# A change to a kernel

A Trainium2 kernel in raw Bass. Each change is traced through the code before it is run; then its result is given, and at the end why.

## The inputs

From the reference program:

~~~python
D_MODEL = 1024
BATCH = 1
SEQ = 512
DEPTH = 1
D_MIX = D_MODEL
D_GROUP = D_MIX // 4
HEAD_DIM = 64
N_HEADS = D_GROUP // HEAD_DIM
Q_BLOCK = 128
RWKV_LORA = 32
CONV_WIDTH = 4
LRU_C = 8.0
RMS_EPS = 1e-6
GN_EPS = 64e-5
N_RWKV_SHIFT = 3 * D_GROUP + 2 * RWKV_LORA
N_IN = 14 * D_GROUP + N_HEADS + 2 * RWKV_LORA
DEPTH_2 = 2
GRID_W = 64
CTX_LEN = 256
N_MIXERS = 4
GROUP_W = D_MODEL // N_MIXERS
MIX_W = N_MIXERS * GROUP_W
N_FOURIER = GROUP_W // HEAD_DIM
N_DIFF = GROUP_W // HEAD_DIM
DIFF_QK = HEAD_DIM // 2
DIFF_V = HEAD_DIM
N_NA = GROUP_W // HEAD_DIM
NA_KH_MAX = 8
NA_KW = 16
N_GMLP = GROUP_W // HEAD_DIM
CHUNK = 128
D_FF = 2816
CONV_W = 3
ROPE_BASE = 10000.0
EPS = 1e-6
IN_W = GROUP_W + 3 * GROUP_W + 3 * GROUP_W + 2 * GROUP_W
_drawn_inputs = setup_inputs
def setup_inputs(seed=0):
    out = dict(first_inputs(seed))
    for name, value in second_inputs(seed + 1).items():
        if name != "x":
            out[name + "_2"] = value
    return out
def setup_inputs(seed=0):
    import zlib
    import numpy as np
    out = dict(_drawn_inputs(seed))
    spreads = {}
    factors = {'rwkv_w2': 8.0,
     'rwkv_a0': 4.527,
     'rwkv_a2': 4.866,
     'rwkv_k_k': 4.205,
     'rwkv_k_a': 3.335,
     'rwkv_ln_g': 4.309,
     'rwkv_ln_b': 8.0,
     'lru_b_a': 8.0,
     'lru_b_x': 8.0,
     'g_mix_2': 8.0,
     'g_ffn_2': 6.663,
     'diff_qn_2': 8.0,
     'diff_kn_2': 8.0,
     'diff_lam_2': 8.0,
     'diff_subln_2': 64.0,
     'na_qn_2': 8.0,
     'na_kn_2': 8.0,
     'na_rpb_2': 64.0,
     'gmlp_norm_2': 8.0,
     'gmlp_b_2': 8.0,
     'ffn_conv_b_2': 7.089}
    for name, (base, spread) in spreads.items():
        noise = np.random.default_rng([zlib.crc32(name.encode()), seed]).standard_normal(out[name].shape)
        drawn = base * np.exp(spread * noise) if base else spread * noise
        out[name] = jnp.asarray(drawn.astype(out[name].dtype))
    for name, factor in factors.items():
        out[name] = (out[name] * factor).astype(out[name].dtype)
    return out
~~~

## The kernel

This version passes the check below. Parts that the changes do not touch are left out, as marked.

~~~python
from contextlib import ExitStack
import numpy as np
import concourse.bass as bass
from concourse import mybir
F32 = mybir.dt.float32
F32R = mybir.dt.float32r
ALU = mybir.AluOpType
ACT = mybir.ActivationFunctionType
AX = mybir.AxisListType.X
ds = bass.ds
P = 128
D = 1024
KD = D // P
S = 512
# ... lines 15 to 19 left out
H = 4
HD = 64
R = 32
# ... lines 23 to 27 left out
PAD = 4
RING = 4
CH = 128
LEVELS = 7
DECAY = float(np.exp(-0.5))
HALF = DECAY * CH / 2
FQ, FK, SQ, SK, RR, RK, RV, MISC, LX, GATE = 0, 2, 4, 6, 8, 10, 12, 14, 15, 17
N1F, N1T = 25, 4
ORDER = (LX, LX + 1, MISC, RK, RK + 1, RR, RR + 1, RV, RV + 1, GATE + 6, GATE + 7, FQ, FQ + 1,
# ... lines 37 to 66 left out
MU_COLUMN = {RR: 0, RR + 1: 1, RK: 2, RK + 1: 3, RV: 4, RV + 1: 5, MISC: 6}
# ... lines 68 to 71 left out
MOD_PAIRS = MOD_UNITS // 2
MOD_PASS = (16, 8)
MOD_ROWS = 32
CONST, CONST_FIRST = {}, {}
# ... lines 76 to 83 stand in the diff
        _table[_name] = (_at, _at + _n)
        _at += _n
PRM = {}
_at = 0
for _name, _n in (("norm_g", KD), ("final_g", KD), ("mu", 7), ("w0", 2), ("a0", 2), ("k_k", 2),
                  ("k_a", 2), ("r_k", 2), ("conv_w", 8), ("conv_b", 2), ("b_a", 2), ("b_x", 2),
                  ("lam", 2), ("b_f", 1), ("c", 2 * KD),
                  ("g_mix", 2 * KD), ("g_ffn", 2 * KD), ("b_ada", 2 * 48), ("conv_b2", 2 * 44),
                  ("conv_w2", 2 * 3 * 44), ("subln", 2), ("dqn", 2), ("dkn", 2), ("nqn", 2), ("nkn", 2),
                  ("gmlp_b", 2 * H)):
    PRM[_name] = (_at, _at + _n)
    _at += _n
NPRM = _at
# ... lines 97 to 109 left out
        self.sem = ctx.enter_context(nc.semaphore(name))
        self.n = 0
        self.base = 0
    def up(self, instruction, by=1):
        instruction.then_inc(self.sem, by)
        self.n += by
        return self.n
def start_phase(K):
    for s in K.signals.values():
        s.base = s.n
# ... lines 120 to 141 left out
    K.met.n = goal
    start_phase(K)
def arena(K, ctx, name, shape, dtype=F32):
    K.serial += 1
    return ctx.enter_context(K.nc.sbuf_tensor(f"{name}_{K.serial}", shape, dtype))
def arena_pair(K, ctx, name, shape):
    return arena(K, ctx, name + "_high", shape, F32R), arena(K, ctx, name + "_low", shape, F32R)
# ... lines 149 to 153 left out
def const(K, name, rows=slice(0, P)):
    if name in CONST:
        a, b = CONST[name]
# ... lines 157 to 162 stand in the diff
def row(K, name, first=0, n=G):
    a = ROW[name][0] + first
    return K.rows_first[:, a:a + n] if a < ROWS_FIRST else K.rows[:, a - ROWS_FIRST:a - ROWS_FIRST + n]
# ... lines 166 to 182 left out
def first_norm(K, src, dst, t, rstd, gain):
# ... lines 184 to 186 left out
    def _(act):
# ... lines 188 to 193 left out
        link(act, K.act_step, act.activation(rstd, K.ps[0][:, :], ACT.Ln, bias=K.eps[:, 0:1], scale=1.0 / D))
        rstd_ready.up(act.activation(rstd, rstd, ACT.Exp, scale=-0.5))
        for k in range(KD):
            act.wait_ge(scaled.sem, scaled.base + k + 1)
            high_ready.up(act.copy(dst[0][:, k, :], t[:, k, :]))
# ... lines 199 to 201 left out
    def _(pe):
        pe.wait_ge(K.signals["loaded"].sem, K.signals["loaded"].n)
        pe.wait_ge(added.sem, added.base + 1)
        stat.up(pe.matmul(K.ps[0][:, :], const(K, "ones"), rstd, start=True, stop=True))
# ... lines 206 to 224 left out
def finish_norm(K, src, dst, parts, t, rstd, extra=None):
# ... lines 226 to 272 left out
def split_moving(K, src, dst, w, units=range(KD)):
# ... lines 274 to 284 left out
def split_high(K, act, i, j, guard=True):
# ... lines 286 to 289 left out
    act.copy(K.w_high[:, q % 2], K.ring[:, q % RING]).then_inc(K.high_split.sem, 1)
def split_low(K, dve, i, j):
    q = K.unit + j
    dve.wait_ge(K.high_split.sem, i * RING + (K.high_split.n + j))
    dve.tensor_tensor(K.w_low[:, q % 2], K.ring[:, q % RING], K.w_high[:, q % 2].bitcast(F32),
                      ALU.subtract).then_inc(K.unit_used.sem, 1)
# ... lines 296 to 298 left out
        split_high(K, act, 0, 0, guard=False)
# ... lines 300 to 328 left out
def unit_part(K, pe, q, j, moving, s, pace=None, order=range(KD)):
    bank, a, b = ((j, 0, S), (4 + j, S, S + C))[s]
# ... lines 331 to 336 left out
def project(K, count, with_ctx, evac_main, evac_ctx, moving, waits=None, paired=False, gather=None, beside=None,
            end=True, order=range(KD)):
    main_free, ctx_free, lat_done = (K.signals[n] for n in ("main_free", "ctx_free", "lat_done"))
    square, gathered, added = (K.signals[n] for n in ("square", "gathered", "added"))
    first = K.unit
# ... lines 342 to 427 left out
def softmax_attention(K, items, neg_lam=None, beside=None, dve_beside=None, act_beside=None,
                      end=True, slots=2, follows=None):
    n_comp = len(items[0]["scores"])
    scored, max_ready, exped, weighted, turned_up, turned_out, mixed, put = (K.signals[n] for n in (
        "scored", "max_ready", "exped", "weighted", "turned_up", "turned_out", "mixed", "put"))
# ... lines 433 to 435 left out
    with ExitStack() as ctx:
# ... lines 437 to 488 left out
                tiles = items[t]["tiles"]
# ... lines 490 to 508 left out
        def _(dve):
            def maxima(t):
                kw, bias = items[t]["kw"], items[t]["bias"]
# ... lines 512 to 517 left out
            def combine(t):
                kw = items[t]["kw"]
# ... lines 520 to 543 left out
        def _(act):
            def exponentials(t):
                kw = items[t]["kw"]
                if t >= depth:
                    act.wait_ge(turned_up.sem, turned_up.base + t - depth + 1)
                for c in range(n_comp):
                    act.wait_ge(max_ready.sem, max_ready.base + t * n_comp + c + 1)
                    exped.up(act.activation(probs[:, t % depth, c, 0:kw], score_tile(t, c, 0, kw), ACT.Exp,
                                            bias=neg_max[:, t, c:c + 1], accum_out=row_sum[:, t, c:c + 1]))
            def copy_turned(t):
# ... lines 554 to 556 left out
                kw = items[t]["kw"]
                turned_out.up(act.copy(turned[:, t % 2, 0:kw], turn_tile(t, 0, kw)))
# ... lines 559 to 568 left out
def to_feature_major(K, y, tiles, put):
    turned_up, put_done = K.signals["turned_up"], K.signals["put"]
    @K.block.tensor
    def _(pe):
        for u in range(2):
            for n, m in enumerate(tiles):
                mm = pe.transpose(K.ps[u][:, n * P:n * P + P], y[:, m, u * P:u * P + P], const(K, "ident"))
            turned_up.up(mm)
    @K.block.vector
    def _(dve):
        for u in range(2):
            dve.wait_ge(turned_up.sem, turned_up.base + u + 1)
            put_done.up(put(dve, u, K.ps[u][:, 0:len(tiles) * P]))
# ... lines 582 to 588 stand in the diff
        for t in range(NT):
            kw = (t + 1) * P
# ... lines 591 to 598 stand in the diff
        modulation_pairs(K, pe, t < len(items))
        turn(pe, t)
    def dve_beside(dve, t):
        normalise(dve, t)
# ... lines 603 to 605 left out
def finish_recurrence(K, p, recurrent, small):
    y, spare, v_tok, bonus = recurrent
    stats, stats2 = small(672, NT * H), small(688, NT * H)
# ... lines 609 to 615 left out
    per_head = lambda ap: ap.unsqueeze(2).to_broadcast([P, NT * H, HD])
    per_tile = lambda ap: ap.unsqueeze(1).to_broadcast([P, NT, G])
    centred, squared, normal, y_done, y_turned, lam_ready, lam_exped = (K.signals[n] for n in (
        "centred", "y_squared", "normal", "y_done", "bank_up", "lam_ready", "lam_exped"))
    def turn(pe, t):
        if t in (10, 11):
# ... lines 622 to 624 left out
            for m in range(NT):
                mm = pe.transpose(K.ps[2 + u][:, m * P:m * P + P], y[:, m, u * P:u * P + P], const(K, "ident"))
# ... lines 627 to 632 left out
    def normalise(dve, t):
        if t == 0:
            link(dve, K.dve_step, dve.tensor_reduce(stats, yh, AX, ALU.add))
            link(dve, K.dve_step, dve.tensor_scalar(stats, stats, 1.0 / HD, None, ALU.mult))
            centred.up(dve.tensor_tensor(yh, yh, per_head(stats), ALU.subtract))
        elif t == 2:
            dve.wait_ge(squared.sem, squared.base + 1)
            centred.up(dve.tensor_reduce(stats2, sqh, AX, ALU.add))
        elif t == 4:
# ... lines 642 to 687 left out
def stick_breaking_attention(K, ctx, p, v, out, parts):
    scored, zed, softp, summed, diff, weighed, mixed, put = (K.signals[n] for n in (
        "scored", "exped", "soft", "summed", "prepared", "weighted", "mixed", "put"))
# ... lines 691 to 748 left out
    def _(act):
# ... lines 750 to 779 left out
        split_high(K, act, 0, 0, guard=False)
        act.wait_ge(put.sem, put.base + H)
# ... lines 782 to 784 left out
    def _(dve):
# ... lines 786 to 794 left out
            softp.up(dve.tensor_tensor(part, part, const(K, "strict_t"), ALU.mult))
# ... lines 796 to 806 left out
        def low(n):
            k = TILE_ORDER[n]
            dve.wait_ge(high_ready.sem, high_ready.base + n + 1)
            low_ready.up(dve.tensor_tensor(parts[1][:, k, :], p[:, GATE + k, PAD:], parts[0][:, k, :].bitcast(F32),
                                           ALU.subtract))
# ... lines 812 to 830 left out
        output(H - 1)
        low(7)
    K.unit_used.n += 1
def recur_and_project(K, pairs, p, v, h, scratch, small):
# ... lines 835 to 840 left out
    fox_gate, fox_soft, bonus_up = sig["fox_gate"], sig["fox_soft"], sig["bonus_up"]
# ... lines 842 to 847 left out
    shifted, low = K.mods_by_row[:, 0], K.mods_by_row[:, 1]
    y = nd[:, :, :].rearrange("p i s -> p (i s)").rearrange("p (c f) -> p c f", c=NT)
    lora, u = small(0, G, slice(0, 64)), small(G, G)
    state = small(2 * G, 2 * HD).rearrange("p (i d) -> p i d", i=2)
# ... lines 852 to 858 stand in the diff
    lru_w = scratch[:, 10].rearrange("p (a b) -> p a b", a=4)
    col = lambda first: p[:, first:first + 2, PAD:PAD + S]
    r, k, vv = col(RR), col(RK), col(RV)
    tok = [x[:, :, :].rearrange("p i s -> p (i s)").rearrange("p (c f) -> p c f", c=NT) for x in (t0, t1, t2, cl)]
    a_tok, b_tok, k_tok, v_tok = tok
    heads = [(e, i) for e in range(2) for i in range(2)]
    wide = lambda ap: ap.unsqueeze(1).to_broadcast([P, 2, P])
    flat = lambda ap: ap.rearrange("p e i t -> p (e i t)")
    four = lambda ap: ap.unsqueeze(1).to_broadcast([P, 4, HD])
    M_BANK, T_BANK, W_BANK = (6, 2), (0, 3), (2, 0)
    STEPS = LEVELS - 1
    rooms = [[scratch[:, n] for n in range(7)],
             [scratch[:, n] for n in range(7, 12)] + [p[:, LX + n, PAD:] for n in range(2)]]
# ... lines 872 to 875 left out
    x_mat = [p[:, RV + b, PAD:PAD + 2 * P].rearrange("p (e i t) -> p e i t", e=2, i=2) for b in range(2)]
    halves = (slice(0, HD), slice(HD, P))
    ta_t = shifted.rearrange("p (b i t) -> p b i t", b=2, i=2)
    w1 = low.rearrange("p (b f) -> p b f", b=2)
    row64 = lambda e: slice(64 * e, 64 * e + HD)
    hcol = lambda e, i: slice(i * P + e * HD, i * P + e * HD + HD)
# ... lines 882 to 890 left out
    def first_high(act, n):
# ... lines 892 to 894 left out
        act.copy(K.w_high[:, n % 2], K.ring[:, q % RING]).then_inc(K.high_split.sem, 1)
    def first_low(dve, n):
# ... lines 897 to 899 left out
        dve.tensor_tensor(K.w_low[:, n % 2], K.ring[:, q % RING], K.w_high[:, n % 2].bitcast(F32),
                          ALU.subtract).then_inc(K.unit_used.sem, 1)
# ... lines 902 to 910 left out
    def _(pe):
        filler = [N_STEADY, 0]
        K.pairs_modulated, K.mods_summed, K.mods_copied = 0, sig["mods_summed"], sig["mods_copied"]
# ... lines 914 to 949 left out
        for j in range(N_STEADY):
# ... lines 951 to 973 left out
            if j == 8:
                pe.wait_ge(kk_out.sem, kk_out.base + 3)
                for c in range(NT):
                    for i in range(2):
                        at = c * H + i * 2
# ... lines 979 to 995 left out
        def produce(c):
# ... lines 997 to 1003 left out
            if c % 2:
                pe.wait_ge(t_out[0].sem, t_out[0].base + c // 2 * LEVELS + 1)
# ... lines 1006 to 1009 left out
            for e in range(2):
                rw = row64(e)
                for n, (l, m) in enumerate(((kk, rate), (rate, kk), (k, kk), (k, r), (rate, r))):
                    for i in range(2):
                        at = (n % 2) * 2 * P + i * P
# ... lines 1015 to 1017 left out
        def level_m(g, lev, b):
# ... lines 1019 to 1021 left out
            pe.wait_ge(t_out[b].sem, t_out[b].base + g * LEVELS + lev)
# ... lines 1023 to 1084 left out
        for g in range(NT // 2):
# ... lines 1086 to 1089 left out
            pe.wait_ge(t_out[1].sem, t_out[1].base + g * LEVELS + 1)
# ... lines 1091 to 1097 left out
            for b in range(2):
                pe.wait_ge(t_out[b].sem, t_out[b].base + (g + 1) * LEVELS)
# ... lines 1100 to 1120 left out
    def _(dve):
        def mix(unit):
            rows = slice(0, 64) if unit == MISC else slice(0, P)
# ... lines 1124 to 1145 left out
        def scan_lru():
# ... lines 1147 to 1150 left out
            for i in range(2):
                dve.tensor_tensor_scan(p[:, LX + i, PAD:], la[:, i], lg[:, i], 0.0, ALU.mult, ALU.add)
        def beside(j):
# ... lines 1154 to 1158 left out
            elif ORDER[j] in MU_COLUMN:
# ... lines 1160 to 1169 left out
            if j == 6:
                dve.wait_ge(K.loaded_rest.sem, K.loaded_rest.n)
                dve.wait_ge(act_out.sem, act_out.base + 1)
                link(dve, K.dve_step, dve.tensor_scalar(nd[:, :, :], nd[:, :, :], -DECAY, None, ALU.mult))
                for i in range(2):
                    ins = dve.tensor_tensor_scan(cl[:, i], const(K, "chunk_keep"), nd[:, i], 0.0, ALU.mult, ALU.add)
                link(dve, K.dve_step, ins)
                kk_out.up(dve.tensor_tensor(nd[:, :, :], cl[:, :, :], nd[:, :, :], ALU.subtract))
# ... lines 1178 to 1191 left out
            if j == 3:
                link(dve, K.dve_step, dve.tensor_scalar(gate, gate, prm(K, "b_f", rows=gate_rows), None, ALU.add))
                fox_gate.up(dve.tensor_scalar(gate_abs, gate, -1.0, None, ALU.mult))
# ... lines 1195 to 1201 stand in the diff
                dve.wait_ge(act_out.sem, act_out.base + 2)
                link(dve, K.dve_step, dve.tensor_tensor(kk[:, :, :], kk[:, :, :], t0[:, :, :], ALU.mult))
                link(dve, K.dve_step, dve.tensor_tensor(rate[:, :, :], rate[:, :, :], kk[:, :, :], ALU.mult))
# ... lines 1205 to 1208 left out
            if j in (10, 11):
                for n in (0, 2) if j == 10 else (4, 6):
                    dve.wait_ge(turned_up.sem, turned_up.base + n + 1)
# ... lines 1212 to 1217 stand in the diff
                    dve.tensor_tensor(lru_gate, p[:, LX + i, PAD:], lru_gate, ALU.mult)
        def take_products(c):
            g, b = divmod(c, 2)
# ... lines 1221 to 1226 left out
            for e in range(2):
                for rows in halves:
                    ins = dve.tensor_copy(a_mat[b][rows, 0, e], prod(0, e)[rows, :, rows])
            taken.up(ins)
            for e in range(2):
                dve.tensor_copy(a_mat[b][halves[1], 1, e], prod(0, e)[halves[1], :, halves[0]])
                for rows in halves:
                    mask = const(K, "level0_t")[rows].unsqueeze(1).to_broadcast([HD, 2, HD])
                    ins = dve.tensor_tensor(t_two[b][rows, 0, e], prod(1, e)[rows, :, rows], mask, ALU.mult)
            dve.wait_ge(taken.sem, taken.base + c + 1)
            ins = dve.tensor_tensor(both(t_two[b][:, 1]), both(a_mat[b][:, 0]), four(const(K, "level")[:, 0:HD]), ALU.mult)
            link(dve, K.dve_step, ins)
            for which in range(2):
                dve.tensor_tensor(both(t_two[b][:, which]), both(t_two[b][:, which]), four(const(K, "ident_half")), ALU.add)
            if g == 0:
                dve.memset(t_t[b][halves[1], :, :, 0:HD], 0.0)
            for e in range(2):
                dve.tensor_tensor(ak_t[b][:, e], prod(2, e), wide(const(K, "strict_t")), ALU.mult)
                dve.tensor_tensor(rk_t[b][:, e], prod(3, e), wide(const(K, "incl_t")), ALU.mult)
                ins = dve.tensor_tensor(rb_t[b][:, e], prod(4, e), wide(const(K, "incl_t")), ALU.mult)
                if e == 1:
                    t_out[b].up(ins)
        def add_level(g, lev, b):
# ... lines 1250 to 1256 left out
            if lev == STEPS - 1:
                dve.wait_ge(t_out[b].sem, t_out[b].n)
                for rows in halves:
# ... lines 1260 to 1315 left out
    def _(act):
# ... lines 1317 to 1365 left out
        def beside(j):
            if j == 0:
                lru_softplus()
                sig["conditioned"].up(act.activation(K.cond[:, :, MOD_ROWS - 2:MOD_ROWS],
                                                     prm(K, "c", 0, 2 * KD).rearrange("p (s k) -> p k s", s=2), ACT.Silu))
            elif j == 2:
                low_rank()
            elif j == 3:
                lru_gates()
            elif j == 4:
                lru_rates()
            elif j == 5:
                square_kk()
                decay_gates()
            elif j == 6:
                lru_roots()
            elif j == 7:
                exp_and_log(act)
                act.wait_ge(fox_gate.sem, fox_gate.base + 1)
                for func, scale, bias in ((ACT.Abs, 1.0, 0.0), (ACT.Exp, -1.0, 0.0)):
# ... lines 1386 to 1391 stand in the diff
                    turned_out[1].up(act.copy(tok[n // 2][:, :, P:2 * P],
                                              K.ps[n % 4][:, :].rearrange("p (c f) -> p c f", c=NT)))
        def finish(j):
            act.wait_ge(K.unit_done.sem, done(j))
            to, bank = p[:, ORDER[j], PAD:PAD + S], bank_of(j)[:, :]
            if ORDER[j] >= GATE:
                fill_free.up(act.activation(to, bank, ACT.Silu))
            elif ORDER[j] in (FQ, FQ + 1):
                fill_free.up(act.activation(to, bank, ACT.Identity, scale=HD ** -0.5))
            else:
                fill_free.up(act.copy(to, bank))
# ... lines 1403 to 1407 left out
        for m in range(NT):
# ... lines 1409 to 1412 left out
            tile_out.up(act.copy(v[:, m, :], K.ps[m][:, :]))
# ... lines 1414 to 1419 left out
        for g in range(NT // 2):
# ... lines 1421 to 1424 left out
            for lev in range(1, LEVELS):
                n = g * STEPS + lev - 1
                for b in range(2):
# ... lines 1428 to 1430 left out
                    rows = slice(0, HD if lev == STEPS else P)
                    m_out[b].up(act.copy(flat(m_mat[b][:, 0])[rows], K.ps[M_BANK[b]][rows, 0:2 * P]))
# ... lines 1433 to 1438 left out
    K.unit = K.unit_used.n = FIRST_ENTRIES
    K.high_split.n = N1T + len(ORDER)
# ... lines 1441 to 1443 left out
def modulation_pairs(K, pe, n):
    for _ in range(min(n, MOD_PAIRS - K.pairs_modulated)):
# ... lines 1446 to 1452 left out
        at = MOD_ROWS - 2 - 2 * row_group
# ... lines 1454 to 1477 left out
    first, groups = ((0, MOD_PASS[0]), (MOD_PASS[0], MOD_PASS[1]))[which]
# ... lines 1479 to 1492 left out
        for n, (name, at) in enumerate((("g_mix", KD), ("g_ffn", 4 * KD))):
# ... lines 1494 to 1498 left out
def modulated_norm(K, layer, which, with_ctx, h, t, rstd, sums, gain=None, eps=None, extra=None):
# ... lines 1500 to 1505 left out
    base = K.signals["low_ready"].n
# ... lines 1507 to 1518 left out
    first = jobs[0][0]
# ... lines 1520 to 1548 left out
    first, base = K.unit, K.unit_done.base
# ... lines 1550 to 1557 left out
        for b, tiles in enumerate(counts):
# ... lines 1559 to 1588 left out
        for b, tiles in enumerate(counts):
# ... lines 1590 to 1614 left out
        for b, tiles in enumerate(counts):
# ... lines 1616 to 1634 left out
def differential_attention(K, layer, ctx_out, p, v, y, h, sq, rs):
    items = []
    for tiles, key_tiles, key0 in ((range(NT), range(MT), 0), (range(NT, MT), range(NT, MT), S))[:1 + ctx_out]:
        kw = len(key_tiles) * P
# ... lines 1639 to 1650 left out
    first, done_base = K.unit, K.unit_done.base
# ... lines 1652 to 1654 left out
    bank = K.ps[7]
# ... lines 1656 to 1713 left out
    for tiles in (range(NT), range(NT, MT))[:1 + ctx_out]:
# ... lines 1715 to 1729 left out
    bank = K.ps[7]
# ... lines 1731 to 1747 left out
        first, last, w = parts[part]
# ... lines 1749 to 1801 left out
        first, last, w = parts[part]
# ... lines 1803 to 1820 left out
        for at, summed, rstd, n in ((1, uv_summed, uv_rstd, 0), (3, y_summed, y_rstd, 1)):
# ... lines 1822 to 1827 left out
            act.wait_ge(K.signals["put"].sem, K.signals["put"].base)
# ... lines 1829 to 1835 left out
    softmax_attention(K, items, None, pe_beside, dve_beside, act_beside, slots=4, follows=K.signals["normed"])
def feed_forward(K, layer, with_ctx, sums, out):
# ... lines 1838 to 1840 left out
    first = K.unit
# ... lines 1842 to 1844 left out
    with ExitStack() as ctx:
# ... lines 1846 to 1855 left out
        put, ctx_put, high_ready, low_ready, out_done, ctx_out_done = (K.signals[n] for n in (
            "put", "ctx_put", "high_ready", "low_ready", "out_done", "ctx_out_done"))
# ... lines 1858 to 1882 left out
        def _(act):
# ... lines 1884 to 1887 left out
            def unit(i, j):
# ... lines 1889 to 1891 left out
                if isinstance(i, int) and (i, j) == (TURNS - 1, 2):
                    act.wait_ge(K.conv_step.sem, products + 10 * i + 5)
                    act.copy(mv[0][0][:, :, 0:W], hidden(0)).then_inc(high_ready.sem, 1)
            in_turns(act, 2 * KF, unit, True)
            split_high(K, act, TURNS - 1, RING + 1)
            act.copy(mv[1][0][:, :, 0:W], hidden(1)).then_inc(high_ready.sem, 1)
        @K.block.vector
        def _(dve):
            def convolve(i, j):
# ... lines 1901 to 1905 left out
                at = 1 + 5 * (j // 2) + 2 * (j % 2)
                for tap in range(3):
                    if tap:
                        dve.wait_ge(K.conv_step.sem, i * STEPS + (K.conv_step.base + at + tap))
# ... lines 1910 to 1935 left out
            def low_part(n):
                dve.wait_ge(high_ready.sem, ahead_high + n + 1)
                dve.tensor_tensor(mv[n][1][:, :, 0:W], hidden(n), mv[n][0][:, :, 0:W].bitcast(F32),
                                  ALU.subtract).then_inc(low_ready.sem, 1)
            STEPS = 10
# ... lines 1941 to 1949 left out
        first, half, more = K.unit, KF // 2, layer == 0
# ... lines 1951 to 1991 left out
        def _(act):
            def each(i, j, n):
                if j > 1:
                    act.wait_ge(K.unit_done.sem, i * RING + (K.unit_done.base + j - 1))
                    act.copy(mv[j % 2][0][:, :, 0:W], hidden(n)).then_inc(high_ready.sem, 1)
# ... lines 1997 to 2023 left out
        def _(dve):
            def each(i, j, n):
                if j > 1:
                    dve.wait_ge(high_ready.sem, i * RING + (high_ready.base + j + 1))
                    dve.tensor_tensor(mv[j % 2][1][:, :, 0:W], hidden(n), mv[j % 2][0][:, :, 0:W].bitcast(F32),
                                      ALU.subtract).then_inc(low_ready.sem, 1)
# ... lines 2030 to 2095 left out
SIGNALS = ("met", "act_step", "dve_step", "conv_step", "unit_used", "loaded_late", "unit_done", "high_split",
# ... lines 2097 to 2101 left out
           "conditioned", "lru_conv", "lru_gated", "lru_taken", "lru_rate", "lru_done", "rwkv_ready", "fill_free", "fox_gate", "fox_soft", "centred", "normal", "y_done", "lam_ready", "lam_exped", "mod_turned", "mod_copied", "bonus_up", "x_again", "gathered", "extra_rstd", "out_done", "ctx_out_done", "x_slice0", "x_slice1", "x_slice2", "x_slice3", "pair_done", "loaded", "padded", "tile_out", "ctx_tile_out", "swapped", "roped",
           "moved", "lat_done", "bank_up", "bank_free", "lambda_ready", "y_squared", "y_summed", "y_rstd", "uv_squared", "uv_summed",
           "uv_rstd", "z_ready", "mods_summed", "mods_copied", "loaded_tables", "loaded_rest", "stored")
N_UNITS = N1F + N1T + KD + MOD_UNITS + 2 * (N2F + 8 + KD + 44 + 22)
def build(nc, dram):
    with ExitStack() as ctx:
        K = Kit()
        K.nc, K.serial, K.unit = nc, 0, 0
        K.signals = {n: Signal(nc, ctx, n) for n in SIGNALS}
        K.met, K.unit_used, K.loaded_late = (K.signals[n] for n in ("met", "unit_used", "loaded_late"))
        K.unit_done, K.high_split = K.signals["unit_done"], K.signals["high_split"]
        K.act_step, K.dve_step, K.conv_step = (K.signals[n] for n in ("act_step", "dve_step", "conv_step"))
        K.slot_full = [Signal(nc, ctx, f"slot_full{j}") for j in range(RING)]
        K.na_values = nc.dram_tensor("na_values", (S, G), F32).ap()
        K.w_units, K.lru_w_dram, K.lora_dram = dram["w_units"], dram["lru_w"], dram["lora"]
        sb = lambda name, shape: ctx.enter_context(nc.sbuf_tensor(name, shape, F32))
        K.psum = ctx.enter_context(nc.psum_tensor("psum", [P, 8 * S], F32))
        K.ps = [K.psum[:, j * S:(j + 1) * S] for j in range(8)]
        K.ring = sb("ring", [P, RING, KD * P])
        K.xT = sb("xT", [P, KD, S + C])
        K.w_high, K.w_low = arena_pair(K, ctx, "unit", [P, 2, KD * P])
        K.cst = sb("constants", [P, width(CONST)])
        K.prm = sb("parameters", [P, NPRM])
        K.rows = sb("row_parameters", [P, NROW - ROWS_FIRST])
        K.sums = sb("sums", [P, S + C])
        K.final = sb("final", [P, 2, KD])
        K.x_slice = [K.signals[f"x_slice{n}"] for n in range(4)]
        K.mods = sb("mods", [P, 2, 6 * KD, 2])
        K.gains = sb("gains", [P, 2, 2, 2, KD])
        scal = sb("scalars", [P, 8])
        K.eps, K.gn_eps, K.one, K.half, K.minus_half, K.eps_squared = (scal[:, j:j + 1] for j in range(6))
        K.neg_lam = scal[:, 6:8]
# ... lines 2134 to 2139 stand in the diff
        loaded, K.loaded_rest = K.signals["loaded"], K.signals["loaded_rest"]
        @K.block.scalar
        def _(act):
# ... lines 2143 to 2147 left out
        def _(pool):
            for at, value in ((K.eps, EPS), (K.gn_eps, GN_EPS), (K.one, 1.0), (K.half, HALF),
                              (K.minus_half, -HALF), (K.eps_squared, EPS * EPS)):
                pool.memset(at, value)
# ... lines 2152 to 2156 left out
        K.unit_done.n = 1
        meet(K)
        @K.block.gpsimd
        def _(pool):
# ... lines 2161 to 2163 left out
            for dst, src in ((K.cst_first[:, :], dram["constants_first"]),
                             (K.rows[:, :], dram["row_parameters"][:, ROWS_FIRST:]),
                             (K.rows_first[:, :], dram["row_parameters"][:, 0:ROWS_FIRST])):
                K.loaded_rest.up(pool.dma_start(dst, src), 16)
        sums, plain = first_block(K, dram)
# ... lines 2169 to 2171 left out
def first_block(K, dram):
    with ExitStack() as ctx:
        p = arena(K, ctx, "p", [P, N1F, PAD + S])
        v = arena(K, ctx, "v", [P, NT, 2 * G])
        main = lambda first, n: p[:, first:first + n, PAD:PAD + S]
        scratch = K.xT[:, :, :].rearrange("p k s -> p (k s)").rearrange("p (n s) -> p n s", s=S)
        small = lambda at, n, rows=slice(0, P): K.sums[rows, at:at + n]
        with ExitStack() as room:
            pairs = [arena(K, room, n, [P, 2, S]) for n in (
# ... lines 2181 to 2209 left out
        one = lambda n: 1.0
# ... lines 2211 to 2213 left out
        project(K, KD, False, add_to_x, None, parts, (pace,), gather=gather, end=False, order=TILE_ORDER,
                beside=lambda dve, n: finish_modulation(K, dve) if n == 0 else None)
    return [(K.sums[:, 0:S], added.n - 2), (K.sums[:, S:S + C], added.n)], (plain[:, :], added.n - 1)
def gated(p, group):
    def put(dve, u, psum, r=slice(0, P), c=slice(0, S)):
        gate = p[r, GATE + 2 * group + u, PAD + c.start:PAD + c.stop]
        return dve.tensor_tensor(gate, psum, gate, ALU.mult)
# ... lines 2221 to 2227 left out
        sums = mixers(K, layer, layer == 0, dram, sums, plain if layer == 0 else None)
        sums = feed_forward(K, layer, layer == 0, sums, dram["out"])
# ... lines 2230 to 2321 left out
        one = lambda n: 1.0
# ... lines 2323 to 2330 left out
def constant_tables():
    tables = [np.zeros((P, width(x)), np.float32) for x in (CONST, CONST_FIRST)]
    i, j = np.arange(P)[:, None], np.arange(P)[None, :]
    def put(name, value):
        a, b = CONST.get(name) or CONST_FIRST[name]
        tables[name not in CONST][:, a:b] = value
    put("ident", i == j)
    put("ones", 1.0)
    put("block32", i // 32 == j // 32)
    put("block64", i // 64 == j // 64)
    put("tri_ge", i >= j)
    put("causal_add", np.where(j > i, NEG, 0.0))
    put("stick_big", np.where(i >= j, -NEG, 0.0))
# ... lines 2344 to 2353 stand in the diff
    for n in range(LEVELS):
        level[:, n] = (i // 2 ** n == j // 2 ** n + 1) & (i // 2 ** n % 2 == 1)
    half = lambda m: np.concatenate([m[:HD, :HD], m[HD:, HD:]])
    put("level", np.concatenate([half(level[:, n]) for n in range(LEVELS - 1)], axis=1))
    put("level0_t", half(level[:, 0].T))
    put("ident_half", half(np.eye(P)))
    put("chunk_keep", np.arange(S)[None, :] % CH != 0)
    d = np.arange(HD)
    angle = 2 * np.pi * np.outer(d, d) / HD
    two = lambda m: np.kron(np.eye(2), m)
    put("dft64", np.concatenate([two(np.cos(angle)), -two(np.sin(angle))], axis=1))
    return tables
def dft_table():
    n = np.arange(S)
    angle = 2 * np.pi * (np.outer(n, n) % S) / S
    both = np.stack([np.cos(angle), np.sin(angle)])
    return np.ascontiguousarray(both.reshape(2, NT, P, S).transpose(2, 0, 1, 3)).astype(np.float32)
def rope_table():
    freqs = 10000.0 ** (-np.arange(8, dtype=np.float32) / 8)
    t = np.arange(S)
    angle = np.concatenate([(t // 64)[None, :] * freqs[:, None], (t % 64)[None, :] * freqs[:, None]])
    full = np.tile(angle, (8, 1))
    return np.stack([np.cos(full), np.sin(full)], axis=1).astype(np.float32)
def tile_units(w):
    n = w.shape[1] // P
    return w.reshape(KD, P, n, P).transpose(2, 1, 0, 3).reshape(n, P, KD * P)
def token_units(w):
    return w.reshape(4, 2, P, S).transpose(0, 2, 1, 3).reshape(4, P, 2 * S)
def down_units(w):
    w = w.reshape(KF // 2, 2, P, 2, 4, P)
    return w.transpose(3, 0, 2, 1, 4, 5).reshape(KF, P, 8 * P)
def lay_out(a):
    cols = lambda w, at, n: w[:, at:at + n]
    g = G
    w1 = a["w_in"][0]
    at = {n: o for n, o in zip(("fq", "fk", "fv", "fg", "ff", "sq", "sk", "sv", "sg", "rw", "rg", "lx", "lg"),
                               np.cumsum([0, g, g, g, g, H, g, g, g, g, 3 * g + 2 * R, g, g]))}
# ... lines 2391 to 2398 stand in the diff
    units = np.concatenate(units)
    mods = np.concatenate([token_units(cols(a["w_ada_2"][l], n, S)) for l in range(2) for n in range(0, 6 * D, S)])
    units = [units[n:n + 1] if kind == "unit" else mods[2 * n:2 * n + 2] for kind, n in FIRST_STREAM]
    units += [mods[2 * len(PAIR_AT):], tile_units(a["w_out"][0])]
    for l in range(2):
        w = a["w_in_2"][l]
        fo, dq, dk, dv, nq, nk, nv, gu, gv = (cols(w, n * g, g) for n in range(9))
        units.append(tile_units(np.concatenate([dk, dq], axis=1)))
        units += [token_units(np.concatenate(both, axis=1)) for both in ((dv, nv), (gu, gv))]
        units.append(tile_units(np.concatenate([nk, nq, fo], axis=1)))
        units.append(tile_units(a["w_out_2"][l]))
        up = a["ffn_up_2"][l].reshape(D, 2, KF, P).transpose(0, 2, 1, 3).reshape(D, 2 * FF)
        units += [tile_units(up), down_units(a["ffn_down_2"][l])]
    w_units = np.concatenate(units)
    prm_table = np.zeros((P, NPRM), np.float32)
    def put(name, values, col=0):
        f = PRM[name][0] + col
        v = np.asarray(values).reshape(-1, P)
        prm_table[:, f:f + len(v)] = v.T
    for name, src in (("norm_g", "norm_g"), ("w0", "rwkv_w0"), ("a0", "rwkv_a0"), ("k_k", "rwkv_k_k"),
                      ("k_a", "rwkv_k_a"), ("r_k", "rwkv_r_k"), ("conv_w", "lru_conv_w"), ("conv_b", "lru_conv_b"),
                      ("b_a", "lru_b_a"), ("b_x", "lru_b_x"), ("lam", "lru_lambda"), ("final_g", "final_g"),
                      ("g_mix", "g_mix_2"), ("g_ffn", "g_ffn_2"), ("b_ada", "b_ada_2"),
                      ("conv_w2", "ffn_conv_2"), ("conv_b2", "ffn_conv_b_2"), ("c", "c_2")):
# ... lines 2423 to 2429 stand in the diff
    put("gmlp_b", a["gmlp_b_2"])
    row_table = np.concatenate([a["rwkv_ln_g"][0], a["rwkv_ln_b"][0],
                                a["gmlp_norm_2"].ravel(), a["diff_lam_2"].ravel()])
    row_table = np.ascontiguousarray(np.broadcast_to(row_table, (P, NROW)))
    lru_w = np.zeros((P, 4, P), np.float32)
# ... lines 2435 to 2438 left out
    lora = np.concatenate([a["rwkv_w2"][0], a["rwkv_a2"][0]])
    rpb = a["na_rpb_2"]
    rows = np.arange(8)
    place = lambda columns: (np.repeat(rows, len(columns)), np.tile(columns, 8))
    shifted = [np.arange(8 + 16 * t, 24 + 16 * t) for t in range(3)] + [np.r_[0:8, 56:64]]
    bias = np.zeros((P, 2, H, 3, 2 * P), np.float32)
    for kind, block in enumerate((0, 1, 3)):
        q_row, q = (x[:, None] for x in place(np.arange(16 * block, 16 * block + 16)))
        k_row, k = (np.concatenate(x)[None, :] for x in zip(*(place(shifted[t]) for t in ((block - 1) % 4, block))))
# ... lines 2448 to 2450 left out
        bias[:, :, :, kind] = np.where(inside, entry, np.float32(NEG)).transpose(2, 0, 1, 3)
    constants, constants_first = constant_tables()
    tokens = lambda x: np.ascontiguousarray(x.reshape(-1, KD, P).transpose(2, 1, 0))
    return {
        "x": tokens(a["x"][0]), "ctx": tokens(a["ctx_2"][0]), "w_units": w_units,
        "constants": constants, "constants_first": constants_first, "parameters": prm_table, "row_parameters": row_table,
        "lru_w": lru_w.reshape(P, -1), "lora": np.ascontiguousarray(lora), "dft": dft_table(), "rope": rope_table(),
# ... lines 2458 to 2460 left out
def kernel(**inputs):
# ... lines 2462 to 2470 left out
    return out.transpose(2, 1, 0).reshape(1, S, D)
~~~

## The check

Each version is built for the chip and then run in the instruction-level simulator with its race detector on. The run must end, and the outputs must be finite and agree with the reference within bounds. A version can fail by a data race, a semaphore race, a deadlock, NaN or inf, wrong values, a read of memory that it has not written, or a refusal by the build. The simulator fills memory that was never written with NaN and refuses most reads of bytes that still belong to an earlier tile. The race detector takes semaphore waits and drains, with what follows from them, as order. Queue order serves between TensorE's matmuls and transposes, except in the row-tile case below; on another engine it does not order a compute instruction's write after an earlier compute instruction's read, whatever the distance. It also counts as data races, when nothing orders them, two engines on one PSUM bank and 32-partition quadrant, reads included; two matmuls from different row tiles of one tiling mode into one bank and quadrant; and two Pool instructions in which different Q7 cores both read or both write the same 16 partitions, the cores being counted from each operand's start partition. A wait on an engine's compute instruction covers its earlier compute instructions. Most reads of SBUF or PSUM bytes last written under another tensor's name are refused, padding included.

## Change 1, to the kernel above

~~~diff
--- before.py
+++ after.py
@@ -76,8 +76,8 @@
 for _table, _entries in (
         (CONST, (("ident", P), ("ones", P), ("block32", P), ("block64", P), ("rope_swap", P),
                  ("dft64", 2 * P))),
-        (CONST_FIRST, (("tri_ge", P), ("causal_add", P), ("stick_big", P), ("strict_t", P), ("incl_t", P),
-                       ("head_row", H * P), ("head_pair", 2), ("fold", MOD_ROWS), ("level", (LEVELS - 1) * HD), ("level0_t", HD), ("ident_half", HD),
+        (CONST_FIRST, (("tri_ge", P), ("stick_big", P), ("causal_add", P), ("strict_t", P), ("incl_t", P),
+                       ("head_row", H), ("head_pair", 2), ("fold", MOD_ROWS), ("level", (LEVELS - 1) * HD), ("level0_t", HD), ("ident_half", HD),
                        ("chunk_keep", S)))):
     _at = 0
     for _name, _n in _entries:
@@ -157,6 +157,9 @@
         return K.cst[rows, a:b]
     a, b = CONST_FIRST[name]
     return K.cst_first[rows, a:b]
+def rounded(K, name, n=0):
+    at = (("ident", "causal_add", "head_row").index(name) + n) * P
+    return K.cst_round[:, at:at + P]
 def prm(K, name, col=0, n=1, rows=slice(0, P)):
     a = PRM[name][0] + col
     return K.prm[rows, a:a + n]
@@ -582,7 +585,6 @@
     meet(K)
 def forgetting_attention(K, p, v, y, put, recurrent, small):
     turn, turned, normalise, normal_act = finish_recurrence(K, p, recurrent, small)
-    gate_rows = slice(64, 96)
     items = []
     for h in range(H):
         i, r = h // 2, slice(64 * (h % 2), 64 * (h % 2) + HD)
@@ -591,8 +593,8 @@
             q = p[r, FQ + i, PAD + t * P:PAD + t * P + P]
             items.append(dict(
                 scores=[[[(q, p[r, FK + i, PAD:PAD + kw], 0, kw),
-                          (const(K, "head_row", gate_rows)[:, h * P:h * P + P], p[gate_rows, MISC, PAD:PAD + kw], 0, kw),
-                          (const(K, "ident"), const(K, "causal_add"), t * P, P)]]],
+                          (rounded(K, "head_row", h), K.fox_gate[:, 0:kw], 0, kw),
+                          (rounded(K, "ident"), rounded(K, "causal_add"), t * P, P)]]],
                 kw=kw, tiles=range(t + 1), bias=None,
                 v=lambda m, h=h: v[:, m, h * HD:h * HD + HD], out=y[:, t, h * HD:h * HD + HD]))
     def pe_beside(pe, t):
@@ -852,7 +854,7 @@
     decay_end = small(640, 2 * NT).rearrange("p (i c) -> p i c", i=2)
     one_less, s8, softplus = small(648, 2), small(650, 2), small(652, 4)
     bonus = small(656, NT * H).rearrange("p (c h) -> p c h", c=NT)
-    gate_rows = slice(64, 64 + H)
+    gate_rows = slice(64, 96 + H)
     gate, gate_abs, gate_min = p[gate_rows, MISC, PAD:], scratch[gate_rows, 11], low[gate_rows, :]
     xc, lr, lg, la, th = (scratch[:, n:n + 2] for n in range(0, 10, 2))
     rkr = xc
@@ -1195,7 +1197,7 @@
             if j == 8:
                 dve.wait_ge(fox_soft.sem, fox_soft.base + 1)
                 link(dve, K.dve_step, dve.tensor_scalar(gate_min, gate, 0.0, -1.0, ALU.min, ALU.mult))
-                dve.tensor_tensor_scan(gate, gate_min, gate_abs, 0.0, ALU.add, ALU.add)
+                fox_gate.up(dve.tensor_tensor_scan(gate, gate_min, gate_abs, 0.0, ALU.add, ALU.add))
             if j == 9:
                 dve.wait_ge(bonus_up.sem, bonus_up.base + 1)
                 dve.tensor_copy(bonus, K.ps[4][:, 0:NT * H].rearrange("p (c h) -> p c h", c=NT))
@@ -1212,6 +1214,8 @@
                     turned_out[0].up(dve.tensor_copy(tok[n // 2][:, :, 0:P],
                                                      K.ps[n % 4][:, :].rearrange("p (c f) -> p c f", c=NT)))
             if j == 12:
+                dve.wait_ge(fox_soft.sem, fox_soft.base + 2)
+                dve.tensor_tensor(K.fox_gate[96:P, :], p[96:P, MISC, PAD:], K.fox_gate[96:P, :].bitcast(F32), ALU.subtract)
                 taken_by(dve, DVE_TAKES + 1)
                 for i in range(2):
                     lru_gate = p[:, GATE + 6 + i, PAD:]
@@ -1386,6 +1390,14 @@
                     link(act, K.act_step, act.activation(gate_abs, gate_abs, func, scale=scale))
                 fox_soft.up(act.activation(gate_abs, gate_abs, ACT.Ln, bias=K.one[gate_rows, 0:1]))
                 decays()
+            elif j == 9:
+                act.wait_ge(fox_gate.sem, fox_gate.base + 2)
+                fox_soft.up(act.copy(K.fox_gate[:, :], p[:, MISC, PAD:]))
+                act.wait_ge(K.loaded_rest.sem, K.loaded_rest.n)
+                act.copy(K.cst_round[:, 0:P], const(K, "ident"))
+                act.copy(K.cst_round[:, P:2 * P], const(K, "causal_add"))
+                act.copy(K.cst_round[:, 2 * P:].rearrange("p (h n) -> p h n", h=H),
+                         const(K, "head_row").unsqueeze(2).to_broadcast([P, H, P]))
             elif j in (10, 11):
                 for n in (1, 3) if j == 10 else (5, 7):
                     act.wait_ge(turned_up.sem, turned_up.base + n + 1)
@@ -2134,6 +2146,8 @@
         first = ctx.enter_context(ExitStack())
         K.cst_first = arena(K, first, "constants_first", [P, width(CONST_FIRST)])
         K.rows_first = arena(K, first, "row_parameters_first", [P, ROWS_FIRST])
+        K.cst_round = arena(K, first, "constants_rounded", [P, (2 + H) * P], F32R)
+        K.fox_gate = arena(K, first, "forget_gate_parts", [P, S], F32R)
         K.cond = arena(K, first, "cond", [P, KD, 2 * MOD_ROWS - 2])
         K.mods_by_row = arena(K, first, "mods_by_row", [P, 2, S])
         K.block = ctx.enter_context(nc.Block())
@@ -2344,10 +2358,7 @@
     put("strict_t", i < j)
     put("incl_t", i <= j)
     put("rope_swap", np.where(i // 32 == j // 32, np.where(i == j + 16, -1.0, np.where(i == j - 16, 1.0, 0.0)), 0.0))
-    head_row = np.zeros((P, H, P))
-    for h in range(H):
-        head_row[64 + h, h] = 1.0
-    put("head_row", head_row.reshape(P, -1))
+    put("head_row", (i >= 64) & (i % 32 == np.arange(H)[None, :]))
     put("head_pair", i // 64 == np.arange(2)[None, :])
     put("fold", i % MOD_ROWS == np.arange(MOD_ROWS)[None, :])
     level = np.zeros((P, LEVELS, P))
@@ -2391,8 +2402,8 @@
     rw = at["rw"]
     blocks = {n: cols(w1, at[n], g) for n in ("fq", "fk", "fv", "fg", "sq", "sk", "sv", "sg", "rg", "lx", "lg")}
     blocks.update(rr=cols(w1, rw, g), rk=cols(w1, rw + g, g), rv=cols(w1, rw + 2 * g, g))
-    blocks["misc"] = np.concatenate([cols(w1, rw + 3 * g, 2 * R), cols(w1, at["ff"], H),
-                                     np.zeros((D, P - 2 * R - H), np.float32)], axis=1)
+    gates = np.concatenate([cols(w1, at["ff"], H), np.zeros((D, 32 - H), np.float32)], axis=1)
+    blocks["misc"] = np.concatenate([cols(w1, rw + 3 * g, 2 * R), gates, gates], axis=1)
     units = [token_units(np.concatenate([blocks["fv"], blocks["sv"]], axis=1))]
     units.append(tile_units(np.concatenate([blocks[n] for n in (
         "lx", "misc", "rk", "rr", "rv", "lg", "fq", "fk", "sq", "sk", "fg", "sg", "rg")], axis=1)))
@@ -2423,7 +2434,8 @@
         put(name, a[src])
     put("c", a["c_ctx_2"], KD)
     put("mu", np.concatenate([a["rwkv_mu"][0], np.zeros(64, np.float32)]))
-    prm_table[64:64 + H, PRM["b_f"][0]] = a["b_forget"][0]
+    for first in (64, 96):
+        prm_table[first:first + H, PRM["b_f"][0]] = a["b_forget"][0]
     for name, src, n in (("dqn", "diff_qn_2", 4), ("dkn", "diff_kn_2", 4), ("nqn", "na_qn_2", 2), ("nkn", "na_kn_2", 2),
                          ("subln", "diff_subln_2", 2)):
         put(name, np.tile(a[src], (1, n)))
~~~

### Trace

1. The hunks, in order.
- CONST_FIRST: `stick_big` and `causal_add` swap places; `head_row` shrinks from H*P to H columns.
- New helper `rounded`: column offsets into `K.cst_round`.
- `forgetting_attention`: local `gate_rows` removed.
- Score items: second and third matmuls take `rounded(...)` and `K.fox_gate[:, 0:kw]`, K=128, float32r.
- `gate_rows` in `recur_and_project` becomes 64..99; touches `p[.., MISC]`, `scratch[.., 11]`, `low`.
- DVE j==8: the scan increments `fox_gate`.
- DVE j==12: wait on `fox_soft.base + 2`, then a subtract into `K.fox_gate[96:P]`.
- ACT j==9: wait on `fox_gate.base + 2`, copy into `K.fox_gate` with `fox_soft.up`, wait on `loaded_rest`, three copies into `K.cst_round`.
- Two new F32R arenas in `first`.
- Host: `head_row` table of H columns; `misc` holds the gates twice; `b_f` at rows 64 and 96.

2. Layout. All accesses go by name through `const`, and `put("head_row", ...)` is now [128, 4], matching H columns. Does the swap matter to a neighbour read of the table? No printed line slices across entries; the lines that use `stick_big` are partly left out.

3. `rounded` offsets. ident: 0..127. causal_add: 128..255. head_row with h: (2+h)*128, so 256, 384, 512, 640, ending at 768 = (2+H)*P. The ACT copies write 0:128, 128:256 and 256:768 as [128, 4, 128] from a [128, 4] source broadcast along the last dim. Every column read has a writer under the name `constants_rounded`.

4. Host arithmetic. `misc` has 64 + 32 + 32 = 128 columns; gates land on partitions 64..67 and 96..99, zeros on 68..95 and 100..127. `head_row` is 1 where i >= 64 and i % 32 == h: rows 64+h and 96+h. The matmul thus adds `fox_gate[64+h] + fox_gate[96+h]` to every query row of head h.

5. Values. ACT writes the rounded cumulative gate on all 128 rows. DVE then replaces rows 96..127 with `p - rounded(p)`. Rows 64+h and 96+h of `p` come from equal weight columns and equal `b_f`, so high plus low restores the gate. Rows 68..95 get `b_f` 0 and scan to a finite sum of about 0.69 per token, multiplied by weight 0. Rows 0..63 hold finite LoRA values, also weight 0. DVE's copy out of PSUM writes `p[:, MISC, PAD:PAD+S]` on all partitions, so nothing is NaN. Ident is exact after rounding, and NEG only needs to stay large.

6. Does the wider `gate_rows` collide? 36 partitions from start 64 span two quadrants, with all operands starting at 64. `gate_min = low[gate_rows]` and `gate_abs = scratch[gate_rows, 11]` are later reused as `w1` and `rooms[1]`, which cover rows 64..67 just as they cover 68..99, so the orders that held for those rows are between the same instructions. `K.one[gate_rows]` is memset on all partitions. The scan reads `gate_min` and `gate_abs` only after both were written over the same 36 rows.

7. Semaphores. `fox_gate`: +1 at DVE j==3, +2 at the scan at j==8; ACT waits +1 at j==7, +2 at j==9. `fox_soft`: +1 at ACT j==7, +2 at the copy at j==9; DVE waits +1 at j==8, +2 at j==12. Each has one incrementing engine, so each value names one instruction. Cycle? ACT at j==9 needs DVE's j==8 scan, which needs ACT j==7, earlier in ACT's queue. DVE's progress to j==8 depends on ACT and PE work of about that trip; those waits are left out. DVE j==12 needs ACT j==9, well before. No printed cycle.

8. ACT's read of `p[:, MISC, PAD:]` now covers rows 0..63, written by DVE `mix` for MISC (ORDER index 2). That write precedes the scan on DVE, and a wait on an engine's compute instruction covers its earlier compute instructions, so `fox_gate.base + 2` orders it. DVE's own copy out of PSUM at j==2 also comes before the scan on DVE and follows through the same wait. Later writes to rows 0..63 of MISC: none is printed.

9. The DVE subtract. It reads `p[96:P, MISC]`, last written by the scan on rows 96..99; the chain scan, `fox_gate` +2, ACT copy, `fox_soft` +2 orders it. It reads and overwrites ACT's rows of `K.fox_gate` under the same wait. Both SBUF inputs start at partition 96, so the quadrant hang in the Trainium skill, VectorE: DVE Perf Modes, does not apply. F32R output with an F32-bitcast input in place stays in one tensor name; `split_low` shows this operand typing is accepted, and ACT copies into F32R appear in `split_high`.

10. `const(K, "ident")` lives in `K.cst`, whose load signal is `loaded` or a left-out one; PE waits on `loaded` in `first_norm`, and ACT's `unit_done` waits follow from PE. `causal_add` and `head_row` come under `loaded_rest`, waited directly.

11. PE's first read of `cst_round` and `fox_gate` is in `softmax_attention`. The three copies and the subtract carry no increment. Later ACT increments (`turned_out[1]`, `m_out`) and DVE increments (`t_out`) are waited by PE, for example `pe.wait_ge(t_out[1].sem, ...)` in the group loop, after `take_products`, which follows j==12 on DVE. The old unsignalled scan was read by PE across the same boundary. The read after write is ordered.

12. The score group. The first matmul stays fp32 with K=64 at rows 0 or 64; the second and third are K=128 float32r. Previously the group mixed K=64, K=32 and K=128 into one bank. The conflict counts only different row tiles of one tiling mode; both new matmuls are full-array, and the K=32 tile is gone. Is an fp32 matmul followed by float32r ones in one accumulation legal? The Trainium skill does not say; each matmul has both operands of one dtype. t=0: kw 128, columns 0..127; t=3: kw 512, causal part at 384..511. Output is 128 partitions, even widths. The issuing lines are left out.

13. Space. `cst_first` loses 508*4 = 2032 bytes; new arenas add 3072 + 2048 = 5120; net +3088 bytes per partition. Persistent: ring 16384, xT 24576, unit pair 16384, cst 3584, sums 3072, small tables a few KiB. First block: p 25*516*4 = 51600, v 8192, mods_by_row 4096, cond 1984, `pairs` 4096 each with the count left out, and `h` left out. The total cannot be formed; `first` appears to close before the second block.

14. Weighing. No printed line yields a certain fault. The riskiest new access is the in-place subtract on `K.fox_gate[96:P]`, closed by `dve.wait_ge(fox_soft.sem, fox_soft.base + 2)`. Open items, in order: SBUF space at +3088 bytes in a heavily reused first block, then the mixed-dtype group, both build refusals if they bite. The forecast is a pass.

Verdict before the run: it passes the check (chance of passing: 70 in 100).

### Result

The version passed the check. It also gave the right result on a Trainium2 chip.

## Why change 1 passed

A near version failed with a data race:

~~~text
PsumBankConflict: PSUM bank conflict (core 0): PE WRITE(psum) and the earlier PE WRITE(psum) both use PSUM bank 0, partitions 0-31, and nothing orders them: the earlier instruction is PE instruction #1548 and engine PE is only synchronized with PE instructions through #1547. PSUM collision: two Tensor Engine matmuls from different row tiles (stationary operands at SBUF partitions 0 and 64, tiling mode 64x128) write the same PSUM bank quadrant (partitions 0-127 and 0-127) without ordering. The PE array runs different row tiles of one tiling mode concurrently; on trn2 this is NRT error 1004 (PSUM_COLLISION) at 4 or more fp32 columns per matmul and silently wrong sums at 1-2 columns.
[cut]
~~~

From that version to this one:

~~~diff
--- before.py
+++ after.py
@@ -158,7 +158,7 @@
     a, b = CONST_FIRST[name]
     return K.cst_first[rows, a:b]
-def rounded(K, name, rows=slice(0, P), col=0):
-    at = {"ident": 0, "causal_add": 1, "head_row": 2}[name] * P + col
-    return K.cst_round[rows, at:at + P]
+def rounded(K, name, n=0):
+    at = (("ident", "causal_add", "head_row").index(name) + n) * P
+    return K.cst_round[:, at:at + P]
 def prm(K, name, col=0, n=1, rows=slice(0, P)):
     a = PRM[name][0] + col
@@ -586,5 +586,4 @@
 def forgetting_attention(K, p, v, y, put, recurrent, small):
     turn, turned, normalise, normal_act = finish_recurrence(K, p, recurrent, small)
-    gate_rows = slice(64, P)
     items = []
     for h in range(H):
@@ -595,5 +594,5 @@
             items.append(dict(
                 scores=[[[(q, p[r, FK + i, PAD:PAD + kw], 0, kw),
-                          (rounded(K, "head_row", gate_rows, h * P), K.fox_gate[gate_rows, 0:kw], 0, kw),
+                          (rounded(K, "head_row", h), K.fox_gate[:, 0:kw], 0, kw),
                           (rounded(K, "ident"), rounded(K, "causal_add"), t * P, P)]]],
                 kw=kw, tiles=range(t + 1), bias=None,
@@ -856,5 +855,5 @@
     one_less, s8, softplus = small(648, 2), small(650, 2), small(652, 4)
     bonus = small(656, NT * H).rearrange("p (c h) -> p c h", c=NT)
-    gate_rows, gate_parts = slice(64, 96 + H), slice(64, P)
+    gate_rows = slice(64, 96 + H)
     gate, gate_abs, gate_min = p[gate_rows, MISC, PAD:], scratch[gate_rows, 11], low[gate_rows, :]
     xc, lr, lg, la, th = (scratch[:, n:n + 2] for n in range(0, 10, 2))
@@ -1394,5 +1393,5 @@
             elif j == 9:
                 act.wait_ge(fox_gate.sem, fox_gate.base + 2)
-                fox_soft.up(act.copy(K.fox_gate[gate_parts, :], p[gate_parts, MISC, PAD:]))
+                fox_soft.up(act.copy(K.fox_gate[:, :], p[:, MISC, PAD:]))
                 act.wait_ge(K.loaded_rest.sem, K.loaded_rest.n)
                 act.copy(K.cst_round[:, 0:P], const(K, "ident"))
~~~

The weak place is the score group in `forgetting_attention`, where three matmuls accumulate into one PSUM bank in TensorE queue order alone. The rule is in the message, and the Trainium skill, PSUM — Partial Sum Buffer, agrees: two matmuls from different row tiles of one tiling mode must not write one bank and quadrant unordered.

The first matmul takes `q` over 64 partitions, from partition 0 for h = 0 and 2. The near version set `gate_rows = slice(64, P)`, so `rounded(K, "head_row", gate_rows, h * P)` was also 64 rows, from partition 64. That matches "SBUF partitions 0 and 64, tiling mode 64x128". Instruction #1548 is likely the `q` matmul of an even head, and the later write likely the gate matmul.

This version is held by `(rounded(K, "head_row", h), K.fox_gate[:, 0:kw], 0, kw)`. Both operands span 128 partitions, so the gate matmul is not a 64-row tile. The wider read needs every row written and finite: `act.copy(K.fox_gate[:, :], p[:, MISC, PAD:])` fills all 128, and `head_row` is zero except on rows 64+h and 96+h.

The kernel before the change also paired `q` at partition 0 with a gate operand at partition 64. There `slice(64, 96)` gave 32 rows, a different tiling mode from the 64-row matmul.

The trace in hindsight. Step 12 decided it: it applied the row-tile rule to the score group and found the second and third matmuls full-array. Step 5 closed the cost of the 128-row read. Step 14 ranked the subtract as riskiest; the near version shows a real hazard in the gate matmul's row count.



The result settles both open doubts: the extra 3088 bytes per partition fit, and the fp32 and float32r matmuls in one group built and gave right values on the chip.

Steps 7, 10, 11, 12 and 13 rested partly on left-out lines: the per-trip waits, the load signal of `K.cst`, the order into `softmax_attention`, the issuing matmuls, and the buffer counts.

To carry over. When a change alters the partition range of a matmul that shares a PSUM bank with others, list each matmul's row count and start partition for every head. Two matmuls from different row tiles of one tiling mode that write one bank and quadrant need an order between them, or a change that ends the pairing, such as one of them widened to 128 rows with all rows written and the extra ones weighted zero.
